# A change to a kernel

A Trainium2 kernel in raw Bass for eight cores. Each change is traced through the code before it is run; then its result is given, and at the end why.

## The inputs

From the reference program:

~~~python
D_MODEL = 1024
BATCH = 8
SEQ = 2048
DEPTH = 2
CHUNK = 64
Q_BLOCK = 128
N_BRANCH = 3
BRANCH_WIDTH = D_MODEL // 2
ATT_HEADS = 4
ATT_QK_DIM = BRANCH_WIDTH // (2 * ATT_HEADS)
ATT_V_DIM = 2 * ATT_QK_DIM
ATT_QK_WIDTH = ATT_HEADS * 2 * ATT_QK_DIM
POOL_GROUPS = 4
POOL_WINDOWS = (2, 4, 8, 16)
POOL_GROUP_DIM = BRANCH_WIDTH // POOL_GROUPS
SGU_GROUPS = 4
SGU_BLOCK = 128
SGU_GROUP_DIM = BRANCH_WIDTH // SGU_GROUPS
IN_SPLIT_SIZES = (ATT_QK_WIDTH, ATT_QK_WIDTH, BRANCH_WIDTH, BRANCH_WIDTH,
                  BRANCH_WIDTH, BRANCH_WIDTH,
                  BRANCH_WIDTH, BRANCH_WIDTH, BRANCH_WIDTH)
IN_WIDTH = sum(IN_SPLIT_SIZES)
NORM_EPS = 1e-6
def setup_inputs(seed: int = 0) -> dict:
    key = jax.random.key(seed)
    ks = jax.random.split(key, 24)
    n = jax.random.normal
    L, D, W = DEPTH, D_MODEL, BRANCH_WIDTH
    return {
        "x": n(ks[0], (BATCH, SEQ, D), jnp.float32),
        "pre_norm_g": 1.0 + 0.05 * n(ks[1], (L, D), jnp.float32),
        "post_norm_g": 1.0 + 0.05 * n(ks[2], (L, D), jnp.float32),
        "w_in": n(ks[3], (L, D, IN_WIDTH), jnp.float32) * D ** -0.5,
        "lambda_q1": 0.1 * n(ks[4], (L, ATT_QK_DIM), jnp.float32),
        "lambda_k1": 0.1 * n(ks[5], (L, ATT_QK_DIM), jnp.float32),
        "lambda_q2": 0.1 * n(ks[6], (L, ATT_QK_DIM), jnp.float32),
        "lambda_k2": 0.1 * n(ks[7], (L, ATT_QK_DIM), jnp.float32),
        "attn_subln_g": 1.0 + 0.05 * n(ks[8], (L, ATT_V_DIM), jnp.float32),
        "pool_w": n(ks[9], (L, POOL_GROUPS, POOL_GROUP_DIM, POOL_GROUP_DIM), jnp.float32) * POOL_GROUP_DIM ** -0.5,
        "pool_b": 0.02 * n(ks[10], (L, POOL_GROUPS, POOL_GROUP_DIM), jnp.float32),
        "pool_scale": 1.0 + 0.1 * n(ks[11], (L, W), jnp.float32),
        "sgu_ln_g": 1.0 + 0.05 * n(ks[12], (L, W), jnp.float32),
        "sgu_ln_b": 0.02 * n(ks[13], (L, W), jnp.float32),
        "sgu_w": n(ks[14], (L, SGU_GROUPS, SGU_BLOCK, SGU_BLOCK), jnp.float32) * SGU_BLOCK ** -0.5,
        "sgu_b": 1.0 + 0.05 * n(ks[15], (L, SGU_GROUPS, SGU_BLOCK), jnp.float32),
        "w_branch": n(ks[16], (L, N_BRANCH, W, D), jnp.float32) * W ** -0.5,
        "w_merge": n(ks[17], (L, D, N_BRANCH * D), jnp.float32) * D ** -0.5,
        "b_merge": 0.02 * n(ks[18], (L, N_BRANCH * D), jnp.float32),
        "w_out": n(ks[19], (L, D, D), jnp.float32) * D ** -0.5,
    }
~~~

## The kernel

This version passes the check below.

~~~python
import math
import numpy as np
import concourse.bass as bass
import concourse.mybir as mybir
from concourse.bass_utils import run_bass_kernel_spmd
F32 = mybir.dt.float32
BF16 = mybir.dt.bfloat16
AF = mybir.ActivationFunctionType
ALU = mybir.AluOpType
L = 2
T = 2048
D = 1024
NT = 16
EPS = 1e-6
NS = 3
SLOT = 4608
NPP = 33
NP = 16 + 1040
WIN_OFF = {"V": (0, 512), "GA": (512, 512), "QK0": (1024, 256), "QK1": (1280, 256), "QK2": (1536, 256),
           "QK3": (1792, 256), "GB": (2048, 512), "PIN": (2560, 512), "GC": (3072, 512), "SU": (3584, 512),
           "SV": (4096, 512)}
BLOCKS = []
for _l in range(L):
    for _k in ("V", "GA", "QK0", "QK1", "QK2", "QK3", "PIN", "GB", "SV", "GC", "SU"):
        BLOCKS.append((_l, _k))
    for _hf in range(2):
        for _c in range(8):
            BLOCKS.append((_l, f"C{_hf}_{_c}"))
        BLOCKS.append((_l, f"WO{_hf}_0"))
        BLOCKS.append((_l, f"WO{_hf}_1"))
BLOCK_NO = {b: i for i, b in enumerate(BLOCKS)}
ITEMS = [(h, qb, kt, kt - 4 * qb) for h in range(4) for qb in range(4) for kt in range(4 * qb + 4)]
NI = len(ITEMS) // 4
POOL_UNITS = [(g, hp) for g in (3, 2, 1, 0) for hp in range(2)]
FIRST_QK = [(0, 0), (0, 4), (0, 1), (0, 5)]
LATER_QK = [(h, u) for h in range(4) for u in (0, 4, 1, 5, 2, 6, 3, 7) if (h, u) not in FIRST_QK]
BLOCK_END = [g for g, (h, qb, kt, r) in enumerate(ITEMS) if r == 3]
BACKGROUND = [[] for _ in ITEMS]
for _n, _hu in enumerate(LATER_QK):
    BACKGROUND[5 * _n].append(("QK",) + _hu)
for _n, _g in enumerate(BLOCK_END[:-1]):
    BACKGROUND[_g + 8].append(("TE", _n // 4, _n % 4))
def o_place(j, m):
    a = 2 * j + m
    return 4 + a // 3, (a % 3) * 130
class Banks:
    def __init__(self):
        self.n = [0] * 8
        self.at = {}
    def take(self, key, b):
        self.n[b] += 1
        self.at[key] = (b, self.n[b])
        return self.n[b]
class Mem:
    pass
def build():
    nc = bass.Bass("TRN2", target_bir_lowering=False)
    M = Mem()
    def din(name, shape):
        return nc.dram_tensor(name, shape, F32, kind="ExternalInput").ap()
    M.x_d = din("x", [T, D])
    M.w_in_d = din("w_in_p", [L, 128, 8, 4608])
    M.w_c_d = din("w_c", [L, 8, 128, SLOT])
    M.w_out_d = din("w_out_p", [L, 128, 8, 1024])
    M.pool_w_d = din("pool_w_p", [L, 128, 4, 128])
    M.sgu_w_d = din("sgu_wT", [L, 128, 4, 128])
    M.vec_pp_d = din("vec_pp", [128, L * NPP])
    M.pre_g_d = din("pre_g_rep", [128, L, 1024])
    M.post_g_d = din("post_g_rep", [128, L, 1024])
    M.ln_g_d = din("ln_g_rep", [128, L, 512])
    M.ln_b_d = din("ln_b_rep", [128, L, 512])
    M.sgu_b_d = din("sgu_b_rep", [128, L, 512])
    M.lam_d = din("lam_rep", [128, L, 4, 64])
    M.ident_d = din("ident", [128, 128])
    M.rcnt_d = din("rcnt", [128, 4, 16])
    M.mask_a_d = din("mask_a", [128, 128])
    M.mask_b_d = din("mask_b", [128, 64])
    M.y_d = nc.dram_tensor("y", [T, D], F32, kind="ExternalOutput").ap()
    sb = nc.alloc_sbuf_tensor
    M.X = sb("X", [128, NT, D], F32)
    M.HT = sb("HT", [128, 8, T], BF16)
    M.YA = sb("YA", [128, 4, T], BF16)
    M.RING = sb("RING", [128, NS, SLOT], BF16)
    M.GREP = sb("GREP", [128, D], F32)
    M.IDENT = sb("IDENT", [128, 128], BF16)
    M.VPP = sb("VPP", [128, L * NPP], F32)
    M.PW = sb("PW", [128, 4, 128], BF16)
    M.SW = sb("SW", [128, 4, 128], BF16)
    M.RCNT = sb("RCNT", [128, 4, 16], F32)
    M.ST = sb("ST", [128, 64], F32)
    M.ST2 = sb("ST2", [128, 64], F32)
    M.JL = sb("JL", [128, 2, 64], F32)
    M.MA = sb("MA", [128, 128], BF16)
    M.MB = sb("MB", [128, 64], BF16)
    M.NHALF = sb("NHALF", [128, 16], F32)
    M.OR = sb("OR", [128, 2, 4], F32)
    M.OSS = sb("OSS", [128, 4], F32)
    M.RS = sb("RS", [128, 4, 2], F32)
    M.PS = nc.alloc_psum_tensor("PS", [128, 8, 512], F32)
    tmp = nc.sbuf_tensor
    with tmp("LAMV", [128, 4, 64], F32) as M.LAMV, tmp("VA", [128, NT, 4, 130], BF16) as M.VA, \
            tmp("OS", [128, 4, 2, 130], F32) as M.OS, tmp("OUN", [128, 4, 128], F32) as M.OUN, \
            tmp("T1", [128, 4, 128], F32) as M.T1:
        with tmp("PTB", [128, 3, 2, 512], BF16) as M.PTB, tmp("QK", [128, 2, 2, T], BF16) as M.QK:
            pass
        with tmp("XS", [128, 2, D], BF16) as M.XS, tmp("JA", [128, D], BF16) as M.JA:
            pass
    with tmp("YB", [128, 4, T], BF16) as M.YB, tmp("YC", [128, 4, T], BF16) as M.YC:
        with tmp("PIN", [128, 2, NP], F32) as M.PIN, tmp("WA", [128, NP], F32) as M.WA, \
                tmp("WB", [128, NP], F32) as M.WB, tmp("PL", [128, 2, 1024], BF16) as M.PL, \
                tmp("T16", [128, 16], F32) as M.T16, tmp("TMPB", [128, 2, 512], BF16) as M.TMPB, \
                tmp("ONB", [128, 2, 4, 128], BF16) as M.ONB:
            pass
        with tmp("LNG", [128, 3, 512], F32) as M.LNG, tmp("GV", [128, NT, 512], BF16) as M.GV, \
                tmp("TMPC", [128, 2, 512], BF16) as M.TMPC, tmp("VN", [128, 512], F32) as M.VN, \
                tmp("VNB", [128, 2, 512], BF16) as M.VNB, tmp("BST", [128, NT, 6], F32) as M.BST, \
                tmp("MV", [128, NT, 2], F32) as M.MV:
            pass
        with tmp("MG", [128, 8, 1024], BF16) as M.MG, tmp("GT", [128, 3, 512], BF16) as M.GT, \
                tmp("M0", [128, 512], F32) as M.M0, tmp("M1", [128, 512], F32) as M.M1, \
                tmp("OT", [128, 2, 512], F32) as M.OT, tmp("JC", [128, 512], BF16) as M.JC:
            pass
    sem = nc.alloc_semaphore
    S = Mem()
    S.vpp, S.rcnt, S.ident, S.mask = sem("vpp_in"), sem("rcnt_in"), sem("ident_in"), sem("mask_in")
    S.x = [sem(f"x_in{g}") for g in range(4)]
    S.ring = [sem(f"ring_in{s}") for s in range(NS)]
    S.grep, S.pw, S.sw, S.lamv = sem("grep_in"), sem("pw_in"), sem("sw_in"), sem("lamv_in")
    S.lng = [sem(f"lng_in{j}") for j in range(3)]
    S.out = sem("y_out")
    S.full = [sem(f"bank_full{b}") for b in range(8)]
    S.drained = [sem(f"bank_drained{b}") for b in range(8)]
    S.lam_exp, S.ss, S.sq = sem("lam_exp"), sem("x_squares"), sem("x_roots")
    S.ssq, S.vn, S.pss, S.psq = sem("sgu_roots"), sem("sgu_scaled"), sem("out_squares"), sem("out_roots")
    S.const, S.lam, S.zero, S.rstd, S.xs = sem("consts_done"), sem("lam_done"), sem("zeros_done"), sem("rstd_done"), sem("xs_done")
    S.dve, S.oss, S.onb, S.pl = sem("dve_step"), sem("o_squares"), sem("onb_done"), sem("pooled")
    S.mv, S.lnc, S.vnb, S.yc = sem("sgu_stats"), sem("sgu_coefs"), sem("vnb_done"), sem("yc_mixed")
    S.pssum, S.xd, S.swz = sem("out_sums"), sem("x_upper_done"), sem("sw_masked")
    S.nhalf, S.oms, S.orstd = sem("minus_half_set"), sem("o_mean_squares"), sem("o_rstd")
    S.yb, S.ycp, S.m0, S.mg, S.xp = sem("yb_done"), sem("yc_gated"), sem("m0_done"), sem("mg_done"), sem("x_lower_done")
    B = Banks()
    last_use = {}
    pe_program(nc, M, S, B, last_use)
    act_program(nc, M, S, B)
    dve_program(nc, M, S, B)
    pool_program(nc, M, S, B, last_use)
    sp_program(nc, M, S, B)
    return nc
def ring_slot(l, kind):
    i = BLOCK_NO[(l, kind)]
    return i % NS, 16 * (i // NS + 1)
def pe_program(nc, M, S, B, last_use):
    pe = nc.tensor
    PS, HT, RING = M.PS, M.HT, M.RING
    seen = {}
    def filled(ins, key):
        b, n = B.at[key]
        ins.then_inc(S.full[b], 1)
    def open_bank(key, b):
        n = B.take(key, b)
        if n > 1:
            pe.wait_ge(S.drained[b], n - 1)
    def wait_drained(key):
        b, n = B.at[key]
        if seen.get(b, 0) < n:
            pe.wait_ge(S.drained[b], n)
            seen[b] = n
    def weights(l, kind):
        s, n = ring_slot(l, kind)
        pe.wait_ge(S.ring[s], n)
        return RING[:, s, :]
    def proj_fm(W, col0, tb, key, b):
        open_bank(key, b)
        for k in range(8):
            ins = pe.matmul(out=PS[:, b, :], lhsT=W[:, k, col0:col0 + 128], rhs=HT[:, k, tb * 512:(tb + 1) * 512],
                            start=(k == 0), stop=(k == 7))
        filled(ins, key)
    def proj_tm(W, t, key, b):
        open_bank(key, b)
        for k in range(8):
            ins = pe.matmul(out=PS[:, b, :], lhsT=HT[:, k, t * 128:(t + 1) * 128], rhs=W[:, k, :],
                            start=(k == 0), stop=(k == 7))
        filled(ins, key)
    def k8(W, n):
        return W[:, 0:8 * n].rearrange("p (k n) -> p k n", k=8)
    pe.wait_ge(S.ident, 16)
    pe.wait_ge(S.mask, 32)
    for l in range(L):
        Wv = None
        def v_tile(t):
            wait_drained(("TR", l, 4 * (t // 4) + 3))
            proj_tm(Wv, t, ("V", l, t), 2 + t % 4)
        for g in range(4):
            for t in range(4 * g, 4 * g + 4):
                pb = 6 + t % 2
                PT = PS[:, pb, :].bitcast(BF16).rearrange("p (k n) -> p k n", k=8)
                pe.wait_ge(S.xs, 16 * l + t + 1)
                open_bank(("TR", l, t), pb)
                for k in range(8):
                    ins = pe.transpose(out=PT[:, k, :], in_=M.XS[:, t % 2, k * 128:(k + 1) * 128], identity=M.IDENT[:])
                filled(ins, ("TR", l, t))
            if g == 1:
                Wv = k8(weights(l, "V"), 512)
            if g >= 1:
                for t in range(4 * g - 4, 4 * g):
                    v_tile(t)
        for t in range(12, 16):
            v_tile(t)
        last_use[(l, "V")] = ("V", l, 15)
        W = k8(weights(l, "GA"), 512)
        for c in range(4):
            for tb in range(4):
                proj_fm(W, c * 128, tb, ("GA", l, c, tb), 4 + tb)
        last_use[(l, "GA")] = ("GA", l, 3, 3)
        holder = {}
        def qk_matmul(h, u, k, b):
            if h not in holder:
                holder[h] = k8(weights(l, f"QK{h}"), 256)
            key = ("QK", l, h, u)
            if k == 0:
                open_bank(key, b)
            col0, tb = (u // 4) * 128, u % 4
            ins = pe.matmul(out=PS[:, b, :], lhsT=holder[h][:, k, col0:col0 + 128],
                            rhs=HT[:, k, tb * 512:(tb + 1) * 512], start=(k == 0), stop=(k == 7))
            if k == 7:
                filled(ins, key)
            if u == 7 and k == 7:
                last_use[(l, f"QK{h}")] = key
        def qk_unit(h, u, b):
            for k in range(8):
                qk_matmul(h, u, k, b)
        def te_unit(h, qb):
            n = 4 * h + qb
            key = ("TE", l, h, qb)
            pe.wait_ge(S.onb, 16 * l + n + 1)
            open_bank(key, 7)
            for j in range(4):
                ins = pe.transpose(out=PS[:, 7, :].bitcast(BF16)[:, j * 128:(j + 1) * 128], in_=M.ONB[:, n % 2, j, :],
                                   identity=M.IDENT[:])
            filled(ins, key)
        def scores(g):
            h, qb, kt, r = ITEMS[g]
            c0 = 128 * max(r, 0)
            b0 = 2 * (g % 2)
            wait_drained(("QK", l, h, 4 + kt // 4))
            wait_drained(("QK", l, h, qb))
            if g < 2:
                pe.wait_ge(S.drained[b0], B.n[b0])
            open_bank(("S", l, g), b0 + 1)
            for m in range(2):
                rows = slice(64 * m, 64 * m + 64)
                ins = pe.matmul(out=PS[:, b0 + m, c0:512], lhsT=M.QK[rows, h % 2, 1, kt * 128:(kt + 1) * 128],
                                rhs=M.QK[rows, h % 2, 0, qb * 512 + c0:(qb + 1) * 512],
                                start=True, stop=(r < 0), skip_group_check=True)
            if r >= 0:
                for m in range(2):
                    rows = slice(64 * m, 64 * m + 64)
                    ins = pe.matmul(out=PS[:, b0 + m, c0:c0 + 64], lhsT=M.MA[rows, :], rhs=M.MB[rows, :],
                                    start=False, stop=True, skip_group_check=True)
            filled(ins, ("S", l, g))
        def weighted(g):
            h, qb, kt, r = ITEMS[g]
            wait_drained(("S", l, g))
            for j in range(max(r, 0), 4):
                for m in range(2):
                    b, c = o_place(j, m)
                    first = kt == 0 and c == 0
                    if first:
                        open_bank(("O", l, h, qb, b), b)
                    ins = pe.matmul(out=PS[:, b, c:c + 130], lhsT=M.PTB[:, g % 3, m, j * 128:(j + 1) * 128],
                                    rhs=M.VA[:, kt, h, 0:130], start=first, stop=(r == j), skip_group_check=True)
                    if (r, j, m) in ((1, 1, 0), (2, 2, 1), (3, 3, 1)):
                        filled(ins, ("O", l, h, qb, b))
        for n, (h, u) in enumerate(FIRST_QK):
            qk_unit(h, u, 4 + n)
        for t in range(12, 16):
            wait_drained(("V", l, t))
        pe.wait_ge(S.zero, l + 1)
        scores(0)
        scores(1)
        for g in range(len(ITEMS)):
            if g + 2 < len(ITEMS):
                scores(g + 2)
            weighted(g)
            for kind, h, n in BACKGROUND[g]:
                if kind == "QK":
                    qk_unit(h, n, 7)
                else:
                    te_unit(h, n)
        Wp = k8(weights(l, "PIN"), 512)
        Wg = k8(weights(l, "GB"), 512)
        pe.wait_ge(S.pw, 16 * (l + 1))
        def pool_mm(ui, rr):
            g, hp = POOL_UNITS[ui]
            pe.wait_ge(S.pl, 8 * l + ui + 1)
            for j in range(2):
                b = (rr + j) % 8
                key = ("PM", l, ui, j)
                open_bank(key, b)
                ins = pe.matmul(out=PS[:, b, :], lhsT=M.PW[:, g, :], rhs=M.PL[:, hp, j * 512:(j + 1) * 512],
                                start=True, stop=True)
                filled(ins, key)
        rr = 0
        for ui, (g, hp) in enumerate(POOL_UNITS):
            for j in range(2):
                proj_fm(Wp, g * 128, 2 * hp + j, ("PIN", l, ui, j), rr % 8)
                rr += 1
            for j in range(2):
                proj_fm(Wg, g * 128, 2 * hp + j, ("GB", l, ui, j), rr % 8)
                rr += 1
            if ui == 0:
                te_unit(3, 3)
            if ui > 0:
                pool_mm(ui - 1, rr)
                rr += 2
        pool_mm(7, rr)
        last_use[(l, "PIN")] = ("PIN", l, 7, 1)
        last_use[(l, "GB")] = ("GB", l, 7, 1)
        W = k8(weights(l, "SV"), 512)
        for t in range(NT):
            proj_tm(W, t, ("SV", l, t), t % 8)
        last_use[(l, "SV")] = ("SV", l, 15)
        Wc = k8(weights(l, "GC"), 512)
        Wu = k8(weights(l, "SU"), 512)
        def gc_su(u):
            tb, c = (u % 16) // 4, u % 4
            if u < 16:
                proj_fm(Wc, c * 128, tb, ("GC", l, u), 4 + u % 4)
            else:
                proj_fm(Wu, c * 128, tb, ("SU", l, u - 16), 4 + u % 4)
        for u in range(8):
            gc_su(u)
        pe.wait_ge(S.sw, 16 * (l + 1))
        pe.wait_ge(S.swz, l + 1)
        u = 8
        for t in range(NT):
            pe.wait_ge(S.vnb, 16 * l + t + 1)
            open_bank(("MX", l, t), t % 4)
            for g in range(4):
                ins = pe.matmul(out=PS[:, t % 4, g * 128:(g + 1) * 128], lhsT=M.VNB[:, t % 2, g * 128:(g + 1) * 128],
                                rhs=M.SW[:, g, :], start=True, stop=True, skip_group_check=True)
            filled(ins, ("MX", l, t))
            for _ in range(2):
                if u < 32:
                    gc_su(u)
                    u += 1
        last_use[(l, "GC")] = ("GC", l, 15)
        last_use[(l, "SU")] = ("SU", l, 15)
        pe.wait_ge(S.yb, 16 * (l + 1))
        pe.wait_ge(S.ycp, 16 * (l + 1))
        pe.wait_ge(S.yc, 16 * (l + 1))
        wait_drained(("TE", l, 3, 3))
        Ys = (M.YA, M.YB, M.YC)
        rr = 0
        for hf in range(2):
            for c in range(8):
                W = weights(l, f"C{hf}_{c}")
                for tbl in range(2):
                    tb = 2 * hf + tbl
                    for n in range(3):
                        b = rr % 8
                        rr += 1
                        key = ("G", l, hf, c, tbl, n)
                        open_bank(key, b)
                        for k in range(8):
                            ins = pe.matmul(out=PS[:, b, :], lhsT=W[:, (n * 8 + k) * 128:(n * 8 + k + 1) * 128],
                                            rhs=HT[:, k, tb * 512:(tb + 1) * 512], start=(k == 0), stop=(k == 7))
                        filled(ins, key)
                    for n in range(3):
                        b = rr % 8
                        rr += 1
                        key = ("BR", l, hf, c, tbl, n)
                        open_bank(key, b)
                        for k in range(4):
                            o = 3072 + (n * 4 + k) * 128
                            ins = pe.matmul(out=PS[:, b, :], lhsT=W[:, o:o + 128],
                                            rhs=Ys[n][:, k, tb * 512:(tb + 1) * 512], start=(k == 0), stop=(k == 3))
                        filled(ins, key)
                last_use[(l, f"C{hf}_{c}")] = ("BR", l, hf, c, 1, 2)
            Wo = [k8(weights(l, f"WO{hf}_{hc}"), 512) for hc in range(2)]
            for tl in range(8):
                t = hf * 8 + tl
                pe.wait_ge(S.mg, 32 * l + 16 * hf + 15 + tl // 4)
                for hc in range(2):
                    b = rr % 8
                    rr += 1
                    key = ("WO", l, t, hc)
                    open_bank(key, b)
                    for k in range(8):
                        ins = pe.matmul(out=PS[:, b, :], lhsT=M.MG[:, k, tl * 128:(tl + 1) * 128], rhs=Wo[hc][:, k, :],
                                        start=(k == 0), stop=(k == 7))
                    filled(ins, key)
            last_use[(l, f"WO{hf}_0")] = ("WO", l, hf * 8 + 7, 0)
            last_use[(l, f"WO{hf}_1")] = ("WO", l, hf * 8 + 7, 1)
def act_program(nc, M, S, B):
    act = nc.scalar
    PS = M.PS
    def wait_full(key):
        b, n = B.at[key]
        act.wait_ge(S.full[b], n)
        return b
    def drain(ins, b):
        ins.then_inc(S.drained[b], 1)
    def pp(l, j):
        return M.VPP[:, l * NPP + j:l * NPP + j + 1]
    act.dma_start(out=M.GREP[:], in_=M.pre_g_d[:, 0, :]).then_inc(S.grep, 16)
    act.dma_start(out=M.LAMV[:], in_=M.lam_d[:, 0]).then_inc(S.lamv, 16)
    act.wait_ge(S.vpp, 16)
    for l in range(L):
        act.wait_ge(S.lam, 4 * l + 2)
        act.activation(out=M.ST[:, 2:4], in_=M.ST[:, 0:2], func=AF.Exp).then_inc(S.lam_exp, 1)
        def stats(g):
            for t in range(4 * g, 4 * g + 4):
                if l == 0:
                    act.wait_ge(S.x[t // 4], 64)
                else:
                    act.wait_ge(S.xp, 16 * (l - 1) + t + 1)
                    act.wait_ge(S.xd, 16 * (l - 1) + t + 1)
                if t > 4 * g:
                    act.wait_ge(S.ss, 16 * l + t)
                act.activation(out=M.JA[:], in_=M.X[:, t, :], func=AF.Square,
                               accum_out=M.ST2[:, 16 + t:17 + t]).then_inc(S.ss, 1)
            act.wait_ge(S.ss, 16 * l + 4 * g + 4)
            act.activation(out=M.ST2[:, 32 + 4 * g:36 + 4 * g], in_=M.ST2[:, 16 + 4 * g:20 + 4 * g],
                           func=AF.Sqrt, scale=1.0 / D, bias=EPS).then_inc(S.sq, 1)
        stats(0)
        for g in range(4):
            if g + 1 < 4:
                stats(g + 1)
            for t in range(4 * g, 4 * g + 4):
                b = wait_full(("TR", l, t))
                PT = PS[:, b, :].bitcast(BF16).rearrange("p (k n) -> p k n", k=8)
                drain(act.copy(out=M.HT[:, :, t * 128:(t + 1) * 128], in_=PT), b)
        for c in range(4):
            for tb in range(4):
                b = wait_full(("GA", l, c, tb))
                drain(act.activation(out=M.YA[:, c, tb * 512:(tb + 1) * 512], in_=PS[:, b, :], func=AF.Silu), b)
        for g, (h, qb, kt, r) in enumerate(ITEMS):
            c0 = 128 * max(r, 0)
            b = wait_full(("S", l, g))
            drain(act.activation(out=M.PTB[:, g % 3, :, c0:512], in_=PS[:, b - 1:b + 1, c0:512], func=AF.Exp,
                                 scale=0.125), b)
        act.wait_ge(S.const, 2 * l + 2)
        def pm_out(ui):
            g, hp = POOL_UNITS[ui]
            for j in range(2):
                p = 2 * ui + j
                b = wait_full(("PM", l, ui, j))
                if p >= 2:
                    act.wait_ge(S.yb, 16 * l + p - 1)
                drain(act.activation(out=M.TMPB[:, j, :], in_=PS[:, b, :], func=AF.Identity, scale=pp(l, 28 + g),
                                     bias=M.ST[:, 10 + g:11 + g]), b)
        for ui, (g, hp) in enumerate(POOL_UNITS):
            for j in range(2):
                c0 = 16 + 16 * hp + j * 512
                b = wait_full(("PIN", l, ui, j))
                if ui >= 2:
                    act.wait_ge(S.pl, 8 * l + ui - 1)
                ins = act.copy(out=M.PIN[:, hp, c0:c0 + 512], in_=PS[:, b, :])
                if hp == 0 and j == 1:
                    if ui >= 1:
                        act.wait_ge(S.pl, 8 * l + ui)
                    ins = act.copy(out=M.PIN[:, 1, 16:32], in_=PS[:, b, 496:512])
                drain(ins, b)
            for j in range(2):
                tb = 2 * hp + j
                b = wait_full(("GB", l, ui, j))
                drain(act.activation(out=M.YB[:, g, tb * 512:(tb + 1) * 512], in_=PS[:, b, :], func=AF.Silu), b)
            if ui > 0:
                pm_out(ui - 1)
        pm_out(7)
        act.wait_ge(S.yb, 16 * (l + 1))
        for t in range(NT):
            b = wait_full(("SV", l, t))
            drain(act.activation(out=M.GV[:, t, :], in_=PS[:, b, :], func=AF.Gelu), b)
        def gc_su(u):
            if u < 16:
                tb, c = u // 4, u % 4
                b = wait_full(("GC", l, u))
                drain(act.activation(out=M.YC[:, c, tb * 512:(tb + 1) * 512], in_=PS[:, b, :], func=AF.Silu), b)
            else:
                s = u - 16
                b = wait_full(("SU", l, s))
                if s >= 2:
                    act.wait_ge(S.ycp, 16 * l + s - 1)
                drain(act.activation(out=M.TMPC[:, s % 2, :], in_=PS[:, b, :], func=AF.Gelu), b)
        def norm(t):
            if t > 0:
                act.wait_ge(S.vnb, 16 * l + t)
            act.activation(out=M.VN[:], in_=M.GV[:, t, :], func=AF.Identity, scale=M.ST2[:, t:t + 1],
                           bias=M.ST2[:, 16 + t:17 + t]).then_inc(S.vn, 1)
        for u in range(8):
            gc_su(u)
        act.wait_ge(S.mv, 16 * (l + 1))
        act.activation(out=M.ST2[:, 32:48], in_=M.MV[:, :, 1], func=AF.Sqrt, scale=1.0, bias=EPS).then_inc(S.ssq, 1)
        act.wait_ge(S.lnc, 2 * (l + 1))
        norm(0)
        u = 8
        for t in range(NT):
            if t + 1 < NT:
                norm(t + 1)
            for _ in range(2):
                if u < 32:
                    gc_su(u)
                    u += 1
        before = None
        for hf in range(2):
            for c in range(8):
                for tbl in range(2):
                    for n in range(3):
                        b = wait_full(("G", l, hf, c, tbl, n))
                        if before is not None:
                            pb, pn = B.at[("BR", l) + before + (n,)]
                            act.wait_ge(S.drained[pb], pn)
                        drain(act.activation(out=M.GT[:, n, :], in_=PS[:, b, :], func=AF.Sigmoid, bias=pp(l, n * 8 + c)), b)
                    before = (hf, c, tbl)
            for tl in range(8):
                t = hf * 8 + tl
                for hc in range(2):
                    b = wait_full(("WO", l, t, hc))
                    if hc == 1:
                        act.wait_ge(S.pss, 32 * l + 2 * t + 1)
                    act.activation(out=M.JC[:], in_=PS[:, b, :], func=AF.Square,
                                   accum_out=M.ST[:, 16 + 2 * t + hc:17 + 2 * t + hc]).then_inc(S.pss, 1)
                act.wait_ge(S.pssum, 16 * l + t + 1)
                act.activation(out=M.ST2[:, 16 + t:17 + t], in_=M.ST2[:, t:t + 1], func=AF.Sqrt, scale=1.0 / D,
                               bias=EPS).then_inc(S.psq, 1)
def dve_program(nc, M, S, B):
    dve = nc.vector
    PS, ST, ST2 = M.PS, M.ST, M.ST2
    steps = [0]
    def wait_full(key):
        b, n = B.at[key]
        dve.wait_ge(S.full[b], n)
        return b
    def wait_drained(key):
        b, n = B.at[key]
        dve.wait_ge(S.drained[b], n)
    def drain(ins, b):
        ins.then_inc(S.drained[b], 1)
    def step(ins):
        ins.then_inc(S.dve, 1)
        steps[0] += 1
    def stepped():
        dve.wait_ge(S.dve, steps[0])
    def pp(l, j, n=1):
        return M.VPP[:, l * NPP + j:l * NPP + j + n]
    dve.wait_ge(S.vpp, 16)
    for l in range(L):
        lam_init = 0.8 - 0.6 * math.exp(-0.3 * l)
        if l > 0:
            dve.wait_ge(S.xp, 16 * l)
            dve.wait_ge(S.xd, 16 * l)
        dve.tensor_scalar(out=ST[:, 9:10], in0=pp(l, 32), scalar1=(1.0 - lam_init), scalar2=None,
                          op0=ALU.mult).then_inc(S.const, 1)
        dve.tensor_tensor(out=ST[:, 10:14], in0=pp(l, 24, 4), in1=pp(l, 28, 4), op=ALU.mult).then_inc(S.const, 1)
        dve.wait_ge(S.lamv, 16 * (l + 1))
        for j in range(2):
            dve.scalar_tensor_tensor(out=M.JL[:, j, :], in0=M.LAMV[:, 2 * j, :], scalar=1.0, in1=M.LAMV[:, 2 * j + 1, :],
                                     op0=ALU.mult, op1=ALU.mult, accum_out=ST[:, j:j + 1]).then_inc(S.lam, 1)
        dve.wait_ge(S.lam_exp, l + 1)
        dve.tensor_tensor(out=ST[:, 4:5], in0=ST[:, 3:4], in1=ST[:, 2:3], op=ALU.subtract).then_inc(S.lam, 1)
        dve.wait_ge(S.lam, 4 * l + 3)
        dve.tensor_scalar(out=ST[:, 8:9], in0=ST[:, 4:5], scalar1=-lam_init, scalar2=None, op0=ALU.add).then_inc(S.lam, 1)
        dve.memset(M.VA[:, :, :, 128:130], 1.0).then_inc(S.zero, 1)
        def recip(g):
            dve.wait_ge(S.sq, 4 * l + g + 1)
            dve.reciprocal(out=ST2[:, 48 + 4 * g:52 + 4 * g], in_=ST2[:, 32 + 4 * g:36 + 4 * g]).then_inc(S.rstd, 1)
        def v_out(t):
            b = wait_full(("V", l, t))
            drain(dve.tensor_copy(out=M.VA[:, t, :, 0:128], in_=PS[:, b, :].rearrange("p (h d) -> p h d", h=4)), b)
        recip(0)
        dve.wait_ge(S.grep, 16 * (2 * l + 1))
        for g in range(4):
            dve.wait_ge(S.rstd, 4 * l + g + 1)
            for t in range(4 * g, 4 * g + 4):
                if t >= 2:
                    wait_full(("TR", l, t - 2))
                dve.scalar_tensor_tensor(out=M.XS[:, t % 2, :], in0=M.X[:, t, :], scalar=ST2[:, 48 + t:49 + t],
                                         in1=M.GREP[:], op0=ALU.mult, op1=ALU.mult).then_inc(S.xs, 1)
            if g + 1 < 4:
                recip(g + 1)
            if g >= 1:
                for t in range(4 * g - 4, 4 * g):
                    v_out(t)
        for t in range(12, 16):
            v_out(t)
        def qk_out(h, u):
            b = wait_full(("QK", l, h, u))
            cs = slice((u % 4) * 512, (u % 4 + 1) * 512)
            drain(dve.tensor_copy(out=M.QK[:, h % 2, u // 4, cs], in_=PS[:, b, :]), b)
        def te_out(h, qb):
            b = wait_full(("TE", l, h, qb))
            ya = M.YA[:, h, qb * 512:(qb + 1) * 512]
            drain(dve.scalar_tensor_tensor(out=ya, in0=PS[:, b, :].bitcast(BF16)[:, 0:512], scalar=ST[:, 9:10], in1=ya,
                                           op0=ALU.mult, op1=ALU.mult), b)
        def o_out(h, qb, b, n):
            wait_full(("O", l, h, qb, b))
            a = 3 * (b - 4)
            drain(dve.tensor_copy(out=M.OS.rearrange("p j m c -> p (j m c)")[:, a * 130:(a + n) * 130],
                                  in_=PS[:, b, 0:n * 130]), b)
        def combine(h, qb):
            for b in range(4, 7):
                wait_drained(("O", l, h, qb, b))
            step(dve.reciprocal(out=M.RS[:], in_=M.OS[:, :, :, 128]))
            stepped()
            step(dve.tensor_scalar(out=M.RS[:, :, 1], in0=M.RS[:, :, 1], scalar1=ST[:, 8:9], scalar2=None, op0=ALU.mult))
            step(dve.tensor_tensor(out=M.OUN[:], in0=M.OS[:, :, 0, 0:128],
                                   in1=M.RS[:, :, 0].unsqueeze(2).to_broadcast([128, 4, 128]), op=ALU.mult))
            stepped()
            step(dve.tensor_tensor(out=M.T1[:], in0=M.OS[:, :, 1, 0:128],
                                   in1=M.RS[:, :, 1].unsqueeze(2).to_broadcast([128, 4, 128]), op=ALU.mult))
            stepped()
            step(dve.tensor_tensor(out=M.OUN[:], in0=M.OUN[:], in1=M.T1[:], op=ALU.add))
            stepped()
            step(dve.tensor_tensor(out=M.T1[:], in0=M.OUN[:], in1=M.OUN[:], op=ALU.mult))
            stepped()
            dve.tensor_reduce(out=M.OSS[:], in_=M.T1[:], op=ALU.add, axis=mybir.AxisListType.X).then_inc(S.oss, 1)
        def onb(h, qb):
            n = 4 * h + qb
            dve.wait_ge(S.orstd, 16 * l + n + 1)
            if n >= 2:
                wait_full(("TE", l, (n - 2) // 4, (n - 2) % 4))
            dve.tensor_tensor(out=M.ONB[:, n % 2, :, :], in0=M.OUN[:],
                              in1=M.OR[:, 1, :].unsqueeze(2).to_broadcast([128, 4, 128]), op=ALU.mult).then_inc(S.onb, 1)
        for h, u in FIRST_QK:
            qk_out(h, u)
        for tb in range(4):
            wait_drained(("GA", l, 3, tb))
        dve.wait_ge(S.lam, 4 * l + 4)
        due = None
        for g, (h, qb, kt, r) in enumerate(ITEMS):
            if r in (1, 2, 3):
                o_out(h, qb, r + 3, 2 if r == 3 else 3)
            if r == 3:
                combine(h, qb)
                due = (g + 3, h, qb)
            if due and g == due[0]:
                onb(*due[1:])
                due = None
            for kind, hh, n in BACKGROUND[g]:
                if kind == "QK":
                    qk_out(hh, n)
                else:
                    te_out(hh, n)
        onb(3, 3)
        dve.memset(M.PIN[:, :, 0:16], 0.0)
        dve.memset(M.WA[:, 0:16], 0.0)
        step(dve.memset(M.WB[:, 0:16], 0.0))
        dve.wait_ge(S.rcnt, 16)
        for ui, (g, hp) in enumerate(POOL_UNITS):
            h0 = 16 * hp
            n = 1024 + h0
            w = 2 ** (g + 1)
            P = M.PIN[:, hp, :]
            wait_drained(("PIN", l, ui, 0))
            wait_drained(("PIN", l, ui, 1))
            src = P
            sh, bi = 1, 0
            while sh < w:
                dst = (M.WA, M.WB)[bi % 2]
                stepped()
                step(dve.tensor_tensor(out=dst[:, 16:16 + n], in0=src[:, 16:16 + n], in1=src[:, 16 - sh:16 - sh + n],
                                       op=ALU.add))
                src = dst
                sh *= 2
                bi += 1
            d0 = 16 + h0
            stepped()
            if ui >= 2:
                wait_full(("PM", l, ui - 2, 1))
            ins = dve.scalar_tensor_tensor(out=M.PL[:, hp, :], in0=src[:, d0:d0 + 1024], scalar=1.0 / w,
                                           in1=P[:, d0:d0 + 1024], op0=ALU.mult, op1=ALU.subtract)
            if hp == 0:
                step(ins)
                step(dve.tensor_tensor(out=M.T16[:], in0=src[:, 16:32], in1=M.RCNT[:, g, :], op=ALU.mult))
                stepped()
                ins = dve.tensor_tensor(out=M.PL[:, 0, 0:16], in0=M.T16[:], in1=P[:, 16:32], op=ALU.subtract)
            ins.then_inc(S.pl, 1)
            if ui == 0:
                te_out(3, 3)
        dve.wait_ge(S.sw, 16 * (l + 1))
        dve.memset(M.SW[64:128, :, 0:64], 0.0).then_inc(S.swz, 1)
        for t in range(NT):
            wait_drained(("SV", l, t))
            step(dve.bn_stats(out=M.BST[:, t, :], in_=M.GV[:, t, :]))
            stepped()
            dve.bn_aggr(out=M.MV[:, t, :], in_=M.BST[:, t, :]).then_inc(S.mv, 1)
        dve.wait_ge(S.ssq, l + 1)
        dve.reciprocal(out=ST2[:, 0:16], in_=ST2[:, 32:48]).then_inc(S.lnc, 1)
        dve.wait_ge(S.lnc, 2 * l + 1)
        dve.scalar_tensor_tensor(out=ST2[:, 16:32], in0=M.MV[:, :, 0], scalar=-1.0, in1=ST2[:, 0:16],
                                 op0=ALU.mult, op1=ALU.mult).then_inc(S.lnc, 1)
        for j in range(3):
            dve.wait_ge(S.lng[j], 16 * (l + 1))
        def norm(t):
            dve.wait_ge(S.vn, 16 * l + t + 1)
            step(dve.tensor_tensor(out=M.VN[:], in0=M.VN[:], in1=M.LNG[:, 0, :], op=ALU.mult))
            if t >= 2:
                wait_full(("MX", l, t - 2))
            stepped()
            dve.tensor_tensor(out=M.VNB[:, t % 2, :], in0=M.VN[:], in1=M.LNG[:, 1, :], op=ALU.add).then_inc(S.vnb, 1)
        norm(0)
        for t in range(NT):
            tb = t // 4
            if t + 1 < NT:
                norm(t + 1)
            b = wait_full(("MX", l, t))
            key = ("MX", l, t)
            drain(dve.tensor_tensor(out=M.GV[:, t, :], in0=PS[:, b, :], in1=M.LNG[:, 2, :], op=ALU.add), b)
            wait_drained(key)
            wait_drained(("GC", l, 4 * tb + 3))
            gated = [s for s in range(4 * tb, 4 * tb + 4) if 4 + s // 2 < t]
            if gated:
                dve.wait_ge(S.ycp, 16 * l + gated[-1] + 1)
            yc = M.YC[:, :, t * 128:(t + 1) * 128]
            dve.tensor_tensor(out=yc, in0=yc, in1=M.GV[:, t, :].rearrange("p (g i) -> p g i", g=4),
                              op=ALU.mult).then_inc(S.yc, 1)
        it = 0
        for hf in range(2):
            for c in range(8):
                for tbl in range(2):
                    done = 32 * l + it
                    for n in range(3):
                        wait_drained(("G", l, hf, c, tbl, n))
                        b = wait_full(("BR", l, hf, c, tbl, n))
                        if n < 2:
                            if done > 0:
                                dve.wait_ge(S.mg, done)
                        else:
                            dve.wait_ge(S.m0, done + 1)
                        drain(dve.tensor_tensor(out=(M.M0, M.M1, M.M1)[n][:], in0=PS[:, b, :], in1=M.GT[:, n, :],
                                                op=ALU.mult), b)
                    it += 1
            dve.wait_ge(S.grep, 16 * (2 * l + 2))
            for tl in range(8):
                t = hf * 8 + tl
                dve.wait_ge(S.pss, 32 * l + 2 * t + 2)
                dve.tensor_tensor(out=ST2[:, t:t + 1], in0=ST[:, 16 + 2 * t:17 + 2 * t], in1=ST[:, 17 + 2 * t:18 + 2 * t],
                                  op=ALU.add).then_inc(S.pssum, 1)
                dve.wait_ge(S.psq, 16 * l + t + 1)
                step(dve.reciprocal(out=ST2[:, 32 + t:33 + t], in_=ST2[:, 16 + t:17 + t]))
                stepped()
                for hc in range(2):
                    b = wait_full(("WO", l, t, hc))
                    if hc == 0 and 16 * l + t > 0:
                        dve.wait_ge(S.xp, 16 * l + t)
                    if hc == 1 and 16 * l + t > 0:
                        dve.wait_ge(S.xd, 16 * l + t)
                    drain(dve.scalar_tensor_tensor(out=M.OT[:, hc, :], in0=PS[:, b, :], scalar=ST2[:, 32 + t:33 + t],
                                                   in1=M.GREP[:, hc * 512:(hc + 1) * 512], op0=ALU.mult, op1=ALU.mult), b)
                wait_drained(("WO", l, t, 1))
                dve.tensor_tensor(out=M.X[:, t, 512:1024], in0=M.X[:, t, 512:1024], in1=M.OT[:, 1, :],
                                  op=ALU.add).then_inc(S.xd, 1)
def pool_program(nc, M, S, B, last_use):
    pool = nc.gpsimd
    nxt = [0]
    def wait_drained(key):
        b, n = B.at[key]
        pool.wait_ge(S.drained[b], n)
    def load():
        i = nxt[0]
        if i >= len(BLOCKS):
            return
        nxt[0] += 1
        l, kind = BLOCKS[i]
        slot = M.RING[:, i % NS, :]
        if i >= NS:
            b, n = B.at[last_use[BLOCKS[i - NS]]]
            pool.wait_ge(S.full[b], n)
        if kind in WIN_OFF:
            c0, n = WIN_OFF[kind]
            out = slot[:, 0:8 * n].rearrange("p (k n) -> p k n", k=8)
            src = M.w_in_d[l, :, :, c0:c0 + n]
        elif kind.startswith("C"):
            out = slot
            src = M.w_c_d[l, int(kind.split("_")[1])]
        else:
            hc = int(kind.split("_")[1])
            out = slot[:, 0:4096].rearrange("p (k n) -> p k n", k=8)
            src = M.w_out_d[l, :, :, hc * 512:(hc + 1) * 512]
        pool.dma_start(out=out, in_=src).then_inc(S.ring[i % NS], 16)
    pool.dma_start(out=M.IDENT[:], in_=M.ident_d).then_inc(S.ident, 16)
    pool.dma_start(out=M.MA[:], in_=M.mask_a_d).then_inc(S.mask, 16)
    pool.dma_start(out=M.MB[:], in_=M.mask_b_d).then_inc(S.mask, 16)
    pool.wait_ge(S.x[0], 64)
    load()
    for g in range(1, 4):
        pool.wait_ge(S.x[g], 64)
    load()
    load()
    for l in range(L):
        if l > 0:
            b, n = B.at[("PM", l - 1, 7, 1)]
            pool.wait_ge(S.full[b], n)
            b, n = B.at[("MX", l - 1, NT - 1)]
            pool.wait_ge(S.full[b], n)
        pool.dma_start(out=M.PW[:], in_=M.pool_w_d[l]).then_inc(S.pw, 16)
        pool.dma_start(out=M.SW[:], in_=M.sgu_w_d[l]).then_inc(S.sw, 16)
        for _ in range(2):
            load()
        if l == 0:
            pool.memset(M.NHALF[:], -0.5).then_inc(S.nhalf, 1)
            pool.wait_ge(S.nhalf, 1)
        for n in range(16):
            if n in (2, 6, 10, 14):
                load()
            pool.wait_ge(S.oss, 16 * l + n + 1)
            pool.tensor_scalar(out=M.OR[:, 0, :], in0=M.OSS[:], scalar1=1.0 / 128, scalar2=EPS, op0=ALU.mult,
                               op1=ALU.add).then_inc(S.oms, 1)
            pool.wait_ge(S.oms, 16 * l + n + 1)
            pool.tensor_tensor(out=M.OR[:, 1, :], in0=M.OR[:, 0, :], in1=M.NHALF[:, 0:4], op=ALU.pow).then_inc(S.orstd, 1)
        for ui in range(9):
            if ui == 7:
                load()
                load()
            if ui > 0:
                g, hp = POOL_UNITS[ui - 1]
                for j in range(2):
                    cs = slice((2 * hp + j) * 512, (2 * hp + j + 1) * 512)
                    wait_drained(("PM", l, ui - 1, j))
                    pool.tensor_tensor(out=M.YB[:, g, cs], in0=M.YB[:, g, cs], in1=M.TMPB[:, j, :],
                                       op=ALU.mult).then_inc(S.yb, 1)
        load()
        load()
        for s in range(16):
            tb, c = s // 4, s % 4
            cs = slice(tb * 512, (tb + 1) * 512)
            wait_drained(("SU", l, s))
            t_hi = min(4 * tb + 3, 4 + s // 2)
            if t_hi >= 4 * tb:
                pool.wait_ge(S.yc, 16 * l + t_hi + 1)
            pool.tensor_tensor(out=M.YC[:, c, cs], in0=M.YC[:, c, cs], in1=M.TMPC[:, s % 2, :],
                               op=ALU.mult).then_inc(S.ycp, 1)
        load()
        it = 0
        for hf in range(2):
            for c in range(8):
                for tbl in range(2):
                    wait_drained(("BR", l, hf, c, tbl, 0))
                    wait_drained(("BR", l, hf, c, tbl, 1))
                    pool.tensor_tensor(out=M.M0[:], in0=M.M0[:], in1=M.M1[:], op=ALU.add).then_inc(S.m0, 1)
                    it += 1
                    wait_drained(("BR", l, hf, c, tbl, 2))
                    pool.wait_ge(S.m0, 32 * l + it)
                    if hf == 1 and c == 0 and tbl == 0:
                        b, n = B.at[("WO", l, 7, 1)]
                        pool.wait_ge(S.full[b], n)
                    pool.tensor_tensor(out=M.MG[:, c, tbl * 512:(tbl + 1) * 512], in0=M.M0[:], in1=M.M1[:],
                                       op=ALU.add).then_inc(S.mg, 1)
                load()
            for tl in range(8):
                t = hf * 8 + tl
                wait_drained(("WO", l, t, 0))
                pool.tensor_tensor(out=M.X[:, t, 0:512], in0=M.X[:, t, 0:512], in1=M.OT[:, 0, :],
                                   op=ALU.add).then_inc(S.xp, 1)
            load()
            load()
def sp_program(nc, M, S, B):
    sp = nc.sync
    sp.dma_start(out=M.VPP[:], in_=M.vec_pp_d).then_inc(S.vpp, 16)
    sp.dma_start(out=M.RCNT[:], in_=M.rcnt_d).then_inc(S.rcnt, 16)
    for t in range(NT):
        sp.dma_start(out=M.X[:, t, :], in_=M.x_d[t * 128:(t + 1) * 128, :]).then_inc(S.x[t // 4], 16)
    for l in range(L):
        if l > 0:
            sp.wait_ge(S.xp, 16 * l)
            sp.wait_ge(S.xd, 16 * l)
            sp.dma_start(out=M.GREP[:], in_=M.pre_g_d[:, l, :]).then_inc(S.grep, 16)
            sp.dma_start(out=M.LAMV[:], in_=M.lam_d[:, l]).then_inc(S.lamv, 16)
        sp.wait_ge(S.xs, 16 * (l + 1))
        sp.dma_start(out=M.GREP[:], in_=M.post_g_d[:, l, :]).then_inc(S.grep, 16)
        sp.wait_ge(S.yb, 16 * (l + 1))
        for j, src in enumerate((M.ln_g_d, M.ln_b_d, M.sgu_b_d)):
            sp.dma_start(out=M.LNG[:, j, :], in_=src[:, l, :]).then_inc(S.lng[j], 16)
    for t in range(NT):
        sp.wait_ge(S.xp, 16 * (L - 1) + t + 1)
        sp.wait_ge(S.xd, 16 * (L - 1) + t + 1)
        sp.dma_start(out=M.y_d[t * 128:(t + 1) * 128, :], in_=M.X[:, t, :]).then_inc(S.out, 16)
    sp.wait_ge(S.out, 16 * NT)
def _prep_weights(inp):
    f = np.float32
    w_in = np.asarray(inp["w_in"], f)
    cols = list(range(1024, 1536)) + list(range(1536, 2048))
    for h in range(4):
        cols += list(range(h * 128, (h + 1) * 128)) + list(range(512 + h * 128, 512 + (h + 1) * 128))
    cols += list(range(2560, 3072)) + list(range(2048, 2560)) + list(range(4096, 4608)) + \
        list(range(3072, 3584)) + list(range(3584, 4096))
    cols = np.array(cols)
    w_in_p = np.ascontiguousarray(w_in[:, :, cols].reshape(L, 8, 128, 4608).transpose(0, 2, 1, 3))
    w_merge = np.asarray(inp["w_merge"], f)
    w_branch = np.asarray(inp["w_branch"], f)
    wm = w_merge.reshape(L, 8, 128, 3, 8, 128)
    wm = wm.transpose(0, 4, 2, 3, 1, 5).reshape(L, 8, 128, 3072)
    wb = w_branch.reshape(L, 3, 4, 128, 8, 128)
    wb = wb.transpose(0, 4, 3, 1, 2, 5).reshape(L, 8, 128, 1536)
    w_c = np.ascontiguousarray(np.concatenate([wm, wb], axis=-1))
    w_out = np.asarray(inp["w_out"], f)
    w_out_p = np.ascontiguousarray(w_out.reshape(L, 8, 128, 1024).transpose(0, 2, 1, 3))
    pool_w_p = np.ascontiguousarray(np.asarray(inp["pool_w"], f).transpose(0, 2, 1, 3))
    sgu_wT = np.ascontiguousarray(np.asarray(inp["sgu_w"], f).transpose(0, 3, 1, 2))
    vec = np.zeros((128, L * NPP), f)
    for l in range(L):
        vec[:, l * NPP:l * NPP + 24] = np.asarray(inp["b_merge"], f)[l].reshape(24, 128).T
        vec[:, l * NPP + 24:l * NPP + 28] = np.asarray(inp["pool_b"], f)[l].T
        vec[:, l * NPP + 28:l * NPP + 32] = np.asarray(inp["pool_scale"], f)[l].reshape(4, 128).T
        vec[:, l * NPP + 32] = np.asarray(inp["attn_subln_g"], f)[l]
    def rep(a):
        a = np.asarray(a, f)
        return np.ascontiguousarray(np.broadcast_to(a[None], (128,) + a.shape))
    lam = np.stack([np.asarray(inp[k], f) for k in ("lambda_q1", "lambda_k1", "lambda_q2", "lambda_k2")], axis=1)
    mask_a, mask_b = np.zeros((128, 128), f), np.zeros((128, 64), f)
    mask_a[0::64, 64:] = 1.0
    mask_b[0::64, :] = -30000.0
    rc = np.zeros((4, 16), f)
    for g in range(4):
        w = 2 ** (g + 1)
        for t in range(16):
            rc[g, t] = 1.0 / min(t + 1, w)
    return {
        "w_in_p": w_in_p, "w_c": w_c, "w_out_p": w_out_p, "pool_w_p": pool_w_p, "sgu_wT": sgu_wT,
        "vec_pp": vec, "pre_g_rep": rep(inp["pre_norm_g"]), "post_g_rep": rep(inp["post_norm_g"]),
        "ln_g_rep": rep(inp["sgu_ln_g"]), "ln_b_rep": rep(inp["sgu_ln_b"]),
        "sgu_b_rep": rep(np.asarray(inp["sgu_b"], f).reshape(L, 512)), "lam_rep": rep(lam),
        "ident": np.eye(128, dtype=f), "rcnt": rep(rc),
        "mask_a": mask_a, "mask_b": mask_b,
    }
def kernel(**inputs):
    x = np.asarray(inputs["x"], np.float32)
    B = x.shape[0]
    shared = _prep_weights(inputs)
    nc = build()
    in_maps = []
    for b in range(B):
        m = dict(shared)
        m["x"] = np.ascontiguousarray(x[b])
        in_maps.append(m)
    res = run_bass_kernel_spmd(nc, in_maps, core_ids=list(range(B)))
    return np.stack([np.asarray(r["y"], np.float32) for r in res.results], axis=0)
~~~

## The check

Each version is built for the chip and then run in the instruction-level simulator with its race detector on. The run must end, and the outputs must be finite and agree with the reference within bounds. A version can fail by a data race, a semaphore race, a deadlock, NaN or inf, wrong values, a read of memory that it has not written, or a refusal by the build. The simulator fills memory that was never written with NaN and refuses most reads of bytes that still belong to an earlier tile.

## Change 1, to the kernel above

~~~diff
--- before.py
+++ after.py
@@ -30,7 +30,6 @@
         BLOCKS.append((_l, f"WO{_hf}_1"))
 BLOCK_NO = {b: i for i, b in enumerate(BLOCKS)}
 ITEMS = [(h, qb, kt, kt - 4 * qb) for h in range(4) for qb in range(4) for kt in range(4 * qb + 4)]
-NI = len(ITEMS) // 4
 POOL_UNITS = [(g, hp) for g in (3, 2, 1, 0) for hp in range(2)]
 FIRST_QK = [(0, 0), (0, 4), (0, 1), (0, 5)]
 LATER_QK = [(h, u) for h in range(4) for u in (0, 4, 1, 5, 2, 6, 3, 7) if (h, u) not in FIRST_QK]
@@ -101,15 +100,15 @@
     with tmp("LAMV", [128, 4, 64], F32) as M.LAMV, tmp("VA", [128, NT, 4, 130], BF16) as M.VA, \
             tmp("OS", [128, 4, 2, 130], F32) as M.OS, tmp("OUN", [128, 4, 128], F32) as M.OUN, \
             tmp("T1", [128, 4, 128], F32) as M.T1:
-        with tmp("PTB", [128, 3, 2, 512], BF16) as M.PTB, tmp("QK", [128, 2, 2, T], BF16) as M.QK:
+        with tmp("PTB", [128, 3, 2, 512], BF16) as M.PTB, tmp("QK", [128, 2, 3, T], BF16) as M.QK, \
+                tmp("ONB", [128, 2, 4, 128], BF16) as M.ONB:
             pass
         with tmp("XS", [128, 2, D], BF16) as M.XS, tmp("JA", [128, D], BF16) as M.JA:
             pass
     with tmp("YB", [128, 4, T], BF16) as M.YB, tmp("YC", [128, 4, T], BF16) as M.YC:
         with tmp("PIN", [128, 2, NP], F32) as M.PIN, tmp("WA", [128, NP], F32) as M.WA, \
                 tmp("WB", [128, NP], F32) as M.WB, tmp("PL", [128, 2, 1024], BF16) as M.PL, \
-                tmp("T16", [128, 16], F32) as M.T16, tmp("TMPB", [128, 2, 512], BF16) as M.TMPB, \
-                tmp("ONB", [128, 2, 4, 128], BF16) as M.ONB:
+                tmp("T16", [128, 16], F32) as M.T16, tmp("TMPB", [128, 2, 512], BF16) as M.TMPB:
             pass
         with tmp("LNG", [128, 3, 512], F32) as M.LNG, tmp("GV", [128, NT, 512], BF16) as M.GV, \
                 tmp("TMPC", [128, 2, 512], BF16) as M.TMPC, tmp("VN", [128, 512], F32) as M.VN, \
@@ -248,14 +247,11 @@
                 pe.wait_ge(S.drained[b0], B.n[b0])
             open_bank(("S", l, g), b0 + 1)
             for m in range(2):
-                rows = slice(64 * m, 64 * m + 64)
-                ins = pe.matmul(out=PS[:, b0 + m, c0:512], lhsT=M.QK[rows, h % 2, 1, kt * 128:(kt + 1) * 128],
-                                rhs=M.QK[rows, h % 2, 0, qb * 512 + c0:(qb + 1) * 512],
+                ins = pe.matmul(out=PS[:, b0 + m, c0:512], lhsT=M.QK[:, h % 2, 2, kt * 128:(kt + 1) * 128],
+                                rhs=M.QK[:, h % 2, m, qb * 512 + c0:(qb + 1) * 512],
                                 start=True, stop=(r < 0), skip_group_check=True)
-            if r >= 0:
-                for m in range(2):
-                    rows = slice(64 * m, 64 * m + 64)
-                    ins = pe.matmul(out=PS[:, b0 + m, c0:c0 + 64], lhsT=M.MA[rows, :], rhs=M.MB[rows, :],
+                if r >= 0:
+                    ins = pe.matmul(out=PS[:, b0 + m, c0:c0 + 64], lhsT=M.MA[:], rhs=M.MB[:],
                                     start=False, stop=True, skip_group_check=True)
             filled(ins, ("S", l, g))
         def weighted(g):
@@ -275,7 +271,7 @@
             qk_unit(h, u, 4 + n)
         for t in range(12, 16):
             wait_drained(("V", l, t))
-        pe.wait_ge(S.zero, l + 1)
+        pe.wait_ge(S.zero, 3 * (l + 1))
         scores(0)
         scores(1)
         for g in range(len(ITEMS)):
@@ -562,6 +558,8 @@
         dve.tensor_tensor(out=ST[:, 4:5], in0=ST[:, 3:4], in1=ST[:, 2:3], op=ALU.subtract).then_inc(S.lam, 1)
         dve.wait_ge(S.lam, 4 * l + 3)
         dve.tensor_scalar(out=ST[:, 8:9], in0=ST[:, 4:5], scalar1=-lam_init, scalar2=None, op0=ALU.add).then_inc(S.lam, 1)
+        dve.memset(M.QK[64:128, :, 0, :], 0.0).then_inc(S.zero, 1)
+        dve.memset(M.QK[0:64, :, 1, :], 0.0).then_inc(S.zero, 1)
         dve.memset(M.VA[:, :, :, 128:130], 1.0).then_inc(S.zero, 1)
         def recip(g):
             dve.wait_ge(S.sq, 4 * l + g + 1)
@@ -588,7 +586,11 @@
         def qk_out(h, u):
             b = wait_full(("QK", l, h, u))
             cs = slice((u % 4) * 512, (u % 4 + 1) * 512)
-            drain(dve.tensor_copy(out=M.QK[:, h % 2, u // 4, cs], in_=PS[:, b, :]), b)
+            if u >= 4:
+                drain(dve.tensor_copy(out=M.QK[:, h % 2, 2, cs], in_=PS[:, b, :]), b)
+            else:
+                dve.tensor_copy(out=M.QK[0:64, h % 2, 0, cs], in_=PS[0:64, b, :])
+                drain(dve.tensor_copy(out=M.QK[64:128, h % 2, 1, cs], in_=PS[64:128, b, :]), b)
         def te_out(h, qb):
             b = wait_full(("TE", l, h, qb))
             ya = M.YA[:, h, qb * 512:(qb + 1) * 512]
@@ -910,8 +912,8 @@
         return np.ascontiguousarray(np.broadcast_to(a[None], (128,) + a.shape))
     lam = np.stack([np.asarray(inp[k], f) for k in ("lambda_q1", "lambda_k1", "lambda_q2", "lambda_k2")], axis=1)
     mask_a, mask_b = np.zeros((128, 128), f), np.zeros((128, 64), f)
-    mask_a[0::64, 64:] = 1.0
-    mask_b[0::64, :] = -30000.0
+    mask_a[0, 64:] = 1.0
+    mask_b[0, :] = -30000.0
     rc = np.zeros((4, 16), f)
     for g in range(4):
         w = 2 ** (g + 1)
~~~

### Trace

1. The hunks, in order.
- `NI = len(ITEMS) // 4` is deleted.
- `M.QK` grows from `[128, 2, 2, T]` to `[128, 2, 3, T]`, and `M.ONB` moves from the pooling scope to the scope of `PTB` and `QK`.
- `scores` uses all 128 rows: K from plane 2, Q from plane `m`. The mask matmul moves inside the `m` loop and uses all of `MA` and `MB`.
- PE waits for `S.zero` at `3 * (l + 1)`.
- DVE gets two memsets on half planes of `QK`, each incrementing `S.zero`.
- `qk_out` splits: K in one copy, Q in two copies of 64 partitions.
- `mask_a` and `mask_b` keep only row 0.

2. `NI`. No printed line reads it after its definition. Closed.

3. Space, in bytes per partition.
- Permanent: X 65536, HT 32768, YA 16384, RING 27648, GREP 4096, IDENT 256, VPP 264, PW and SW 2048, RCNT, ST and ST2 768, JL 512, MA 256, MB 128, NHALF 64, OR, OSS and RS 80. Total 150808.
- Attention: LAMV 1024, VA 16640, OS 4160, OUN 2048, T1 2048 reach 176728; PTB 6144 reaches 182872; QK 24576 reaches 207448; ONB 2048 reaches 209496.
- The Trainium skill's SBUF page gives about 208 KiB usable, which is 212992. About 3,300 bytes remain. The untouched SGU scope reaches 212760, so the attention scope is not even the peak. It fits.

4. Overlays, taking scopes as a stack. XS and JA occupy 176728 to 182872, exactly PTB's bytes. Would the early QK memset, at the start of a layer, destroy XS or JA while they are live? QK begins at 182872, where JA ends. They do not meet.

5. What else lies under the enlarged QK (182872 to 207448) and ONB (207448 to 209496)?
- YC ends at 183576.
- PIN 183576 to 192024, WA to 196248, WB to 200472, PL to 204568, T16 to 204632, TMPB to 206680.
- LNG to 189720, GV to 206104, TMPC to 208152, VN to 210200.
- MG to 199960, GT to 203032, M0 to 205080, M1 to 207128, OT to 211224.

6. Can layer 1's memsets hit layer 0's readers? Before them DVE executes `dve.wait_ge(S.xp, 16 * l)` and `dve.wait_ge(S.xd, 16 * l)`, values 16 and 16. OT's last Pool read is the instruction that brings `xp` to 16. MG's PE reads end with the WO matmuls, whose full counts DVE waited for; YC's end with the BR matmuls, likewise. M0 and M1 were last read by Pool under `S.mg`; PE waits for 32 before the last WO tiles, and DVE waits for those. GT is read by DVE itself, ahead of the increment that brings `xd` to 16, for which DVE waits. TMPC's Pool reads precede `ycp` 16, on which PE waits before BR. Everything under QK is retired. In layer 0 there is no earlier tenant.

7. Can the following pooling phase overwrite QK while PE reads it? The last scores are item 159. DVE's memsets of PIN, WA and WB come after `o_out(3, 3, 6, 2)`, which waits for a bank filled by `weighted(159)`, later on PE than every score. ACT writes PIN only after a PIN projection is full, also later on PE. PL follows PIN being drained, and TMPB follows PM. The tensor-engine page says matmuls complete in program order. Closed.

8. ONB's new place: the last transpose, `te_unit(3, 3)`, runs in the first pooling unit. Does anything land on 207448 to 209496 before it? TMPB ends at 206680. TMPC and VN reach there but are written after SU is full and after `S.mv` respectively, both behind SV matmuls that follow that transpose on PE. Closed. Layer 1's ONB writes follow OT's reads through the `xp` and `xd` waits of step 6.

9. Are all operand bytes of the new score matmul written? For `m = 0`, rhs is plane 0: rows 0 to 63 from `out=M.QK[0:64, h % 2, 0, cs]`, rows 64 to 127 from `memset(M.QK[64:128, :, 0, :], 0.0)`. For `m = 1`, rows 64 to 127 come from the second copy and rows 0 to 63 from the second memset. Both memsets have `:` on the head-parity axis, so heads 0 to 3 are covered. Plane 2 gets all 128 rows when `u >= 4`. Copies never touch the zero halves, so head 2 reusing parity 0 keeps them. Layer 1 rewrites the zeros after the overlays have spoilt them.

10. The values: contraction over 128 rows of K with half-zero Q gives the old 64-row product for each `m`. Plane 2 was plane 1 in the old layout (`u // 4 == 1`, K), so the roles hold. The mask previously used one nonzero row in each half, 0 and 64. Now all 128 rows contract, and row 0 alone contributes -30000 once. With both rows kept it would have doubled, but that is not what is written.

11. The new matmul order is score bank `b0`, mask `b0`, score `b0 + 1`, mask `b0 + 1`. The score has `start=True`, clearing its own bank; the mask with `start=False` adds to columns `c0:c0 + 64`, just written by the score. For item 0 (`r = 0`) that is banks 0 and 1, columns 0 to 63. For item 10, `(0, 1, 6, 2)`, `c0 = 256` in banks 0 and 1. For item 159 (`r = 3`) it is banks 2 and 3 at `c0 = 384`. `filled` is attached to the last instruction of either branch. For `r < 0` it is the `m = 1` score. Closed.

12. `S.zero`: DVE makes three increments per layer, all before the V copies. PE waits for 3, then 6. Only the third memset brings the count to 3, and the increments are on one engine. Layer 1's first increment cannot satisfy layer 0's wait early, being after it. PE reaches no wait that the memsets depend on within the layer. No deadlock and no ambiguity.

13. The Q copy: the first `dve.tensor_copy(...[0:64...])` carries no increment; only the second drains. Can PE see `drained` while the first is unfinished, or reuse the bank? The Trainium skill's VectorE page models an instruction whose input or output starts in a new quadrant as held until all earlier Vector instructions finish. The second starts at partition 64, the first at 0, in PSUM and SBUF alike; the increment on the second, a later compute instruction of the same engine, covers the first. One drain per unit keeps the bank counts: the bank's `take` is once per key.

14. Legality: half-tile copies have one PSUM input at partitions 0 and 64 and an SBUF bf16 output; memsets start at 64 and 0. No instruction has two SBUF inputs in different quadrants. The matmuls have K = 128 on both operands and N at most 512. Closed.

15. WAR on QK rotation: the first copy for head 2 is background item 60, while head 0's scores end at item 39. PE's QK unit precedes DVE's copy through `wait_full`. Closed.

16. Weighing: no fault was found. The riskiest new access is the pair of layer-1 memsets over the preceding layer's overlays, closed by the `S.xp` and `S.xd` waits; next is the undrained first Q copy, closed by the increment on the second copy. The forecast is that the check passes.

Verdict before the run: it passes the check (chance of passing: 94 in 100).

### Result

The version passed the check. It also gave the right result on a Trainium2 chip.

## Why change 1 passed

A near version read memory that it had not written, or went out of bounds:

~~~text
RuntimeError: Attempt to read data for sbuf tensor QK (id: 31) accessed memory that's potentially conflicting with
  - ONB (line 111, 
~~~

From that version to this one:

~~~diff
--- before.py
+++ after.py
@@ -101,5 +101,6 @@
             tmp("OS", [128, 4, 2, 130], F32) as M.OS, tmp("OUN", [128, 4, 128], F32) as M.OUN, \
             tmp("T1", [128, 4, 128], F32) as M.T1:
-        with tmp("PTB", [128, 3, 2, 512], BF16) as M.PTB, tmp("QK", [128, 2, 3, T], BF16) as M.QK:
+        with tmp("PTB", [128, 3, 2, 512], BF16) as M.PTB, tmp("QK", [128, 2, 3, T], BF16) as M.QK, \
+                tmp("ONB", [128, 2, 4, 128], BF16) as M.ONB:
             pass
         with tmp("XS", [128, 2, D], BF16) as M.XS, tmp("JA", [128, D], BF16) as M.JA:
@@ -108,6 +109,5 @@
         with tmp("PIN", [128, 2, NP], F32) as M.PIN, tmp("WA", [128, NP], F32) as M.WA, \
                 tmp("WB", [128, NP], F32) as M.WB, tmp("PL", [128, 2, 1024], BF16) as M.PL, \
-                tmp("T16", [128, 16], F32) as M.T16, tmp("TMPB", [128, 2, 512], BF16) as M.TMPB, \
-                tmp("ONB", [128, 2, 4, 128], BF16) as M.ONB:
+                tmp("T16", [128, 16], F32) as M.T16, tmp("TMPB", [128, 2, 512], BF16) as M.TMPB:
             pass
         with tmp("LNG", [128, 3, 512], F32) as M.LNG, tmp("GV", [128, NT, 512], BF16) as M.GV, \
~~~

The change was easiest to break in where `ONB` lies. With three planes, `QK` takes 24576 bytes per partition, from 182872 to 207448. `ONB` now stands after `QK` in one scope, `tmp("ONB", [128, 2, 4, 128], BF16) as M.ONB:`, at 207448 to 209496, so the two cannot share bytes.

In the near version `ONB` still followed `TMPB` in the pooling scope, at 206680 to 208728. The last 768 bytes of `QK` lay under it: K of the odd heads (`h % 2 == 1`), columns 1664 to 2047. `onb` writes `ONB` during attention, while `scores` still reads those keys. The message says this: a read of `QK` conflicts with `ONB`. With two planes `QK` ended at 199256, which protected the old placement.

The rule comes from the code and the message: tensors in sibling scopes reuse addresses, and most reads of bytes that another tensor has since written are refused.

The new place is safe against later tenants too. `TMPC` and `VN` reach it only after SV matmuls that follow `te_unit(3, 3)` on PE. In layer 1 the waits on `S.xp` and `S.xd` retire the old tenants.

The trace in hindsight. The forecast was right. Steps 3, 5 and 8 decided it: the recount again gives `QK` at 182872 to 207448, `ONB` at 207448 to 209496, and a peak of 212760 in the SGU scope. Step 8 closed the new place of `ONB`, but no step said why it had to move: at its old place it would have shared 768 bytes with `QK`. Step 16 ranked the layer-1 memsets as riskiest, while the near run shows the placement to be at least as sharp. The passes in the simulator and on the chip agree with steps 3 and 10 on space and mask values. For the undrained first Q copy, the reason is the increment on the second copy, a later compute instruction of the same engine.

To carry over. When a tensor in one scope grows, recompute byte ranges against tensors of sibling scopes that are written while it is still read. A tensor declared in one phase's scope but used in another's is safe only while those ranges stay apart.
